# A change to a kernel

A Trainium2 kernel in raw Bass. Each change is traced through the code before it is run; then its result is given, and at the end why.

## The inputs

From the reference program:

~~~python
D_MODEL = 1024
BATCH = 1
SEQ = 256
DEPTH = 1
DEC_BATCH = 8
DEC_SEQ = 4
PAST_LEN = 1024
PAGE_SIZE = 128
ATTN_WIDTH = D_MODEL // 2
SSM_WIDTH = D_MODEL - ATTN_WIDTH
HEAD_DIM = 64
N_HEADS = ATTN_WIDTH // HEAD_DIM
DILATED_GROUPS = ((128, 1), (512, 4), (2048, 16))
MAX_WINDOW = max(w for w, _ in DILATED_GROUPS)
SSM_GROUP = 16
N_SSM_GROUPS = SSM_WIDTH // SSM_GROUP
SSM_STATE = 64
MIX_IN = 3 * ATTN_WIDTH + SSM_WIDTH
N_EXPERTS = 32
TOP_K = 4
D_FF = D_MODEL
SWIGLU_LIMIT = 7.0
SWIGLU_ALPHA = 1.702
MOE_BLOCK = 128
RMS_EPS = 1e-5
NEG_INF = -1e30
kernel_name = "hymba_dilated_s5_moe_step"
~~~

The reference program's inputs, by name, type and shape:

~~~text
x_prompt: float32 [1, 256, 1024]
x_sample: float32 [8, 4, 1024]
cache_k: float32 [1, 8, 1024, 8, 64]
cache_v: float32 [1, 8, 1024, 8, 64]
state_ssm_re: float32 [1, 8, 32, 64]
state_ssm_im: float32 [1, 8, 32, 64]
norm_mix_g: float32 [1, 1024]
w_in: float32 [1, 1024, 2048]
attn_out_norm_g: float32 [1, 512]
ssm_a_re: float32 [1, 32, 64]
ssm_a_im: float32 [1, 32, 64]
ssm_log_dt: float32 [1, 32]
ssm_b_re: float32 [1, 32, 64, 16]
ssm_b_im: float32 [1, 32, 64, 16]
ssm_c_re: float32 [1, 32, 16, 64]
ssm_c_im: float32 [1, 32, 16, 64]
ssm_d: float32 [1, 32, 16]
w_glu: float32 [1, 512, 512]
b_glu: float32 [1, 512]
ssm_out_norm_g: float32 [1, 512]
w_out: float32 [1, 1024, 1024]
norm_ffn_g: float32 [1, 1024]
w_router: float32 [1, 1024, 32]
b_router: float32 [1, 32]
w_moe1: float32 [1, 32, 1024, 2048]
b_moe1: float32 [1, 32, 2048]
w_moe2: float32 [1, 32, 1024, 1024]
b_moe2: float32 [1, 32, 1024]
norm_final_g: float32 [1024]
~~~

## The kernel

This version passes the check below. Parts that the changes do not touch are left out, as marked.

~~~python
from contextlib import ExitStack
import numpy as np
import concourse.bass as bass
from concourse import mybir
F32 = mybir.dt.float32
I32 = mybir.dt.int32
U32 = mybir.dt.uint32
ALU = mybir.AluOpType
ACT = mybir.ActivationFunctionType
AX = mybir.AxisListType.X
P = 128
D = 1024
J = D // P
SEQ, NB, NSEQ = 256, 8, 4
NS = NB * NSEQ
NTOK = SEQ + NS
TILES = [(0, P), (P, P), (SEQ, NS)]
H, HD = 8, 64
SCALE = HD ** -0.5
PAST = 1024
NEXP, TOPK, DFF = 32, 4, 1024
CAP = 64
CHUNKS = -(-NTOK // CAP)
NI = 16
HALF = SEQ // 2
EPS = 1e-5
ALPHA, LIMIT = 1.702, 7.0
NEG = -1e30
TWO_PI = 6.283185307179586
TP_HI = 6.28125
TP_LO = TWO_PI - TP_HI
ROUND = 1.5 * 2.0 ** 23
PI_IN = 3.1415925
G_A = 0.7978845608028654 * 2.0
G_B = 0.044715
C_ID, C_TRI, C_BP, C_BS, C_IOTA, C_GM = 0, 128, 256, 640, 1472, 1792
C_ALL = 1920
def window_bias(delta):
    n = (((delta >= 0) & (delta <= 128)).astype(int)
         + ((delta >= 0) & (delta <= 512) & (delta % 4 == 0))
         + ((delta >= 0) & (delta <= 2048) & (delta % 16 == 0)))
    return np.where(n > 0, np.log(np.maximum(n, 1)), NEG)
def constants():
# ... lines 44 to 55 left out
        at = C_BS + 512 + 160 * half
# ... lines 57 to 60 left out
    c[:, C_IOTA:C_IOTA + 320] = np.arange(320)
    c[:, C_GM:C_GM + P] = (f // 16) % 2 == p // 64
    return c
def decoder_step(nc, I, O):
    with ExitStack() as ctx:
        def sb(name, shape, dt=F32):
            return ctx.enter_context(nc.sbuf_tensor(name, shape, dt))
        def sem(name):
            return ctx.enter_context(nc.semaphore(name))
        ring = sb("ring", [P, 6, 4096])
        w_in = ring[:, 0:4, :].rearrange("p s n -> p (s n)").rearrange("p (g j n) -> p g j n", g=4, j=J)
# ... lines 72 to 75 left out
        con = sb("con", [P, C_ALL])
        ident = con[:, C_ID:C_ID + P]
        tri = con[:, C_TRI:C_TRI + P]
        iota = con[:, C_IOTA:C_IOTA + 320]
        gmask = con[:, C_GM:C_GM + P]
        x = sb("x", [P, 3, D])
        accT = sb("accT", [P, J, NTOK])
        uni = sb("uni", [P, 8704])
# ... lines 84 to 88 left out
        xe = uni[:, o:o + 512].rearrange("p (j s) -> p j s", j=J)
        act_in = uni[:, o + 512:o + 1536].rearrange("p (b g m s) -> p b g m s", b=2, g=2, m=4)
        sig = uni[:, o + 1536:o + 2048].rearrange("p (b m s) -> p b m s", b=2, m=4)
        mid = uni[:, o + 2048:o + 2560].rearrange("p (b m s) -> p b m s", b=2, m=4)
        yT = uni[:, o + 2560:o + 3072]
        y = uni[0:CAP, o + 3072:o + 4096]
        sel = uni[:, o + 4096:o + 4288].rearrange("p (t s) -> p t s", t=3)
        selg = uni[:, o + 4288:o + 4480].rearrange("p (t s) -> p t s", t=3)
        selT = uni[0:CAP, o + 4480:o + 4768]
        b1T = uni[:, o + 4768:o + 5280].rearrange("p (e m) -> p e m", e=NEXP)
        posm = uni[:, o + 5280:o + 5376].rearrange("p (e t) -> p e t", e=NEXP)
        gate = uni[:, o + 5376:o + 5472].rearrange("p (e t) -> p e t", e=NEXP)
        tmp = sb("tmp", [P, 4096])
# ... lines 102 to 110 left out
        b1_rows = tmp[0:NEXP, 0:2048]
        b2_rows = tmp[0:NEXP, 2048:3072]
        g_row = tmp[:, 3072:4096]
        kv_rows = sb("kv_rows", [P, 2, 3, 512])
        aT = sb("aT", [P, 4, NTOK])
        yS = sb("yS", [P, 4, NTOK])
        w_glu = sb("w_glu", [P, 4, 512])
        par = sb("par", [P, 256])
        ld = sb("ld", [P, 4])
        prm = sb("prm", [P, 24, NI])
        PA_LR, PA_LI, PA_RD, PA_TH, PA_R, PA_C, PA_S, PA_AR, PA_AI, PA_FR, PA_FI = range(11)
        s5 = ring[:, 4:6, :].rearrange("p s n -> p (s n)")
        s5_at = [0]
        def s5_buf(n):
            s5_at[0] += n
            return s5[:, s5_at[0] - n:s5_at[0]]
# ... lines 127 to 153 left out
        gT = sb("gT", [NEXP, NTOK])
# ... lines 155 to 159 left out
        ps = ctx.enter_context(nc.psum_tensor("ps", [P, 8, 512], F32))
        names = """x con prm win0 win1 wglu wout late gff gfi b1 kload0 kload1 vload0 vload1 vload2 vload3
# ... lines 162 to 164 left out
            gel1 gel2 gg glu_ps glu sq sqA ssq ms2 rt2 mix wo_ps x2 ss3 ms3 rt3 h hT_ps hT lg rout posps posm cntr gT_ps gT b2ps acc0 b1T_ps b1T
            init wfree sel gath xe selT_ps selT mm1 glin sgm midr mm2 yTr y_ps yr comb acc chain_a chain_v chain_p swc gex ysv
            fin_ps x3 ss4 ms4 rt4 yfin""".split()
        S = {n: sem("s_" + n) for n in names}
        s_w = [sem(f"s_w{k}") for k in range(6)]
        NPRM = 17
        def bc(ap, shape):
            return ap.broadcast_to(shape)
        block = ctx.enter_context(nc.Block())
        def piece(e, k):
            if k < 4:
                src = I["w_moe1"][0, e, :, :] if isinstance(e, int) else I["w_moe1"][0, bass.ds(e, 1), :, :].rearrange("a d f -> (a d) f")
                return ring[:, k, :].rearrange("p (j n) -> p j n", j=2), src.rearrange("(p j) n -> p j n", j=J)[:, 2 * k:2 * k + 2, :]
            src = I["w_moe2"][0, e, :, :] if isinstance(e, int) else I["w_moe2"][0, bass.ds(e, 1), :, :].rearrange("a d f -> (a d) f")
            return ring[:, k, :].rearrange("p (m n) -> p m n", m=4), src.rearrange("(m q) n -> q m n", q=P)[:, 4 * (k - 4):4 * (k - 3), :]
        def run_experts(eng, chunk):
            done = eng.alloc_register()
            eng.reg_mov(done, 0)
            with eng.Fori(0, NEXP) as e:
                count = eng.value_load(cnt[0:1, bass.ds(e, 1)], min_val=0, max_val=NTOK)
                with eng.If(count > CAP):
                    with eng.Fori(1, CHUNKS) as c:
                        with eng.If(count > c * CAP):
                            chunk(eng.snap(done, min_val=0, max_val=NEXP * CHUNKS), e, c * CAP, False)
                            eng.reg_add(done, done, 1)
                chunk(eng.snap(done, min_val=0, max_val=NEXP * CHUNKS), e, 0, True)
                eng.reg_add(done, done, 1)
            return eng.snap(done, min_val=0, max_val=NEXP * CHUNKS)
        @block.sync
        def _(sp):
# ... lines 195 to 203 left out
            def load_cache(name, dst, b, sm):
                c = I[name][0, b].rearrange("r h e -> r (h e)")
                sp.dma_start(dst[:, 0:2048], c[512:1024].rearrange("(p j) n -> p (j n)", j=4)).then_inc(sm, 16)
                lo = c[0:512].rearrange("(i s) n -> s i n", s=16)
                for s in range(4):
                    sp.dma_start(dst[32 * s:32 * s + 32, 2048:2560], lo[s]).then_inc(sm, 16)
# ... lines 210 to 230 left out
            sp.dma_start(b1_rows, I["b_moe1"][0]).then_inc(S["b1"], 16)
            sp.dma_start(b2_rows, I["b_moe2"][0]).then_inc(S["b1"], 16)
            sp.dma_start(g_row, I["norm_ffn_g"].broadcast_to([P, D])).then_inc(S["gff"], 16)
            for k in range(4):
                sp.dma_start(*piece(0, k)).then_inc(s_w[k], 16)
            sp.wait_ge(S["wo_ps"], 3)
            for k in range(4, 6):
                sp.dma_start(*piece(0, k)).then_inc(s_w[k], 16)
            sp.wait_ge(S["h"], 3)
            sp.dma_start(g_row, I["norm_final_g"].rearrange("(a d) -> a d", a=1).broadcast_to([P, D])).then_inc(S["gfi"], 16)
            with sp.Fori(1, NEXP) as e:
                for k in range(6):
                    sp.wait_ge(S["wfree"], e * 6 + (k - 5))
                    sp.dma_start(*piece(e, k)).then_inc(s_w[k], 16)
# ... lines 245 to 248 left out
        @block.gpsimd
        def _(pool):
            chain = [0]
            def link(ins):
                chain[0] += 1
                ins.then_inc(S["chain_p"], 1)
                pool.wait_ge(S["chain_p"], chain[0])
            tt = pool.tensor_tensor
            pool.wait_ge(S["exps"], 1)
            link(pool.tensor_copy(e_tab[:, 0, :, 0:1], prm[:, PA_C, :].unsqueeze(2)))
            link(pool.tensor_copy(e_tab[:, 1, :, 0:1], prm[:, PA_S, :].unsqueeze(2)))
            m = 1
            while m < HALF:
                re, im = e_tab[:, 0, :, 0:m], e_tab[:, 1, :, 0:m]
                cr = bc(e_tab[:, 0, :, m - 1:m], [P, NI, m])
                ci = bc(e_tab[:, 1, :, m - 1:m], [P, NI, m])
                t1, t2 = e_tmp[:, 0, :, 0:m], e_tmp[:, 1, :, 0:m]
                link(tt(t1, re, cr, ALU.mult))
                link(tt(t2, im, ci, ALU.mult))
                link(tt(e_tab[:, 0, :, m:2 * m], t1, t2, ALU.subtract))
                link(tt(t1, re, ci, ALU.mult))
                link(tt(t2, im, cr, ALU.mult))
                ins = tt(e_tab[:, 1, :, m:2 * m], t1, t2, ALU.add)
                m *= 2
                if m < HALF:
                    link(ins)
            ins.then_inc(S["etab"], 1)
            pool.wait_ge(S["etab"], 1)
            for i in range(NI):
                b = i % 2
                er, ei = e_tab[:, 0, i, :], e_tab[:, 1, i, :]
                pool.wait_ge(S["g1"], i + 1)
                if i >= 1:
                    pool.wait_ge(S["hhi"], i)
                if i >= 2:
                    pool.wait_ge(S["yps"], i - 1)
                gr, gi = ssm_g[:, b, 0, 1, :], ssm_g[:, b, 1, 1, :]
                tt(ssm_p[:, 0, :], gr, er, ALU.mult)
                tt(ssm_p[:, 1, :], gi, er, ALU.mult)
                tt(ssm_p[:, 2, :], gi, ei, ALU.mult)
                link(tt(ssm_p[:, 3, :], gr, ei, ALU.mult))
                tt(ssm_h[:, b, 0, HALF:], ssm_p[:, 0, :], ssm_p[:, 2, :], ALU.subtract)
                tt(ssm_h[:, b, 1, HALF:], ssm_p[:, 1, :], ssm_p[:, 3, :], ALU.add).then_inc(S["hhi"], 1)
                pool.wait_ge(S["hhi"], i + 1)
                ins = pool.tensor_copy(hf[:, :, i:i + 1], ssm_h[:, b, :, SEQ - 1:SEQ])
            ins.then_inc(S["hfin"], 1)
        @block.scalar
        def _(act):
            chain = [0]
            def link(ins):
                chain[0] += 1
                ins.then_inc(S["chain_a"], 1)
                act.wait_ge(S["chain_a"], chain[0])
            def small(dst, src):
                act.dma_start(dst, src).then_inc(S["prm"], 16)
            A = act.activation
# ... lines 305 to 399 left out
            for j in range(1, J, 2):
                act.wait_ge(S["hT_ps"], j + 1)
                A(accT[:, j, :], ps[:, j, 0:NTOK], ACT.Copy).then_inc(S["xT_a"], 1)
            for t, (_, n) in enumerate(TILES):
                act.wait_ge(S["rout"], t + 1)
                A(top[0:n, t, 12:16], top[0:n, t, 8:12], ACT.Exp, accum_out=top[0:n, t, 20:21]).then_inc(S["gex"], 1)
            act.wait_ge(S["gT_ps"], 1)
            A(gT[:, :], ps[0:NEXP, 4, 0:NTOK], ACT.Copy).then_inc(S["gT"], 1)
            act.wait_ge(S["b1T_ps"], 1)
            for gl in range(2):
                for hf_ in range(2):
                    src = ps[:, 5, 256 * gl + 128 * hf_:256 * gl + 128 * hf_ + 128].rearrange("p (m e) -> p e m", m=4)
                    ins = A(b1T[:, :, 8 * hf_ + 4 * gl:8 * hf_ + 4 * gl + 4], src, ACT.Copy)
            ins.then_inc(S["b1T"], 1)
            for j in range(J):
                act.wait_ge(S["b2ps"], j + 1)
                A(accT[:, j, :], ps[:, 6 + j % 2, 0:NTOK], ACT.Copy).then_inc(S["acc0"], 1)
            def chunk(n, e, first, last):
                act.wait_ge(S["gath"], n + 1)
                A(xe, ps[:, 0, :].rearrange("p (j s) -> p j s", j=J), ACT.Copy).then_inc(S["xe"], 1)
                act.wait_ge(S["selT_ps"], n + 2)
                A(selT, ps[0:CAP, 4, 0:NTOK], ACT.Copy).then_inc(S["selT"], 1)
                for b in range(2):
                    act.wait_ge(S["glin"], n * 2 + (b + 1))
                    A(sig[:, b], act_in[:, b, 0], ACT.Sigmoid, scale=ALPHA).then_inc(S["sgm"], 1)
                act.wait_ge(S["mm2"], n + 1)
                A(yT, ps[:, 3, :], ACT.Copy).then_inc(S["yTr"], 1)
                act.wait_ge(S["y_ps"], n + 1)
                A(y.rearrange("p (a n) -> p a n", a=2), ps[0:CAP, 5:7, :], ACT.Copy).then_inc(S["yr"], 1)
            act.wait_ge(S["cntr"], 1)
            run_experts(act, chunk)
            for t, (_, n) in enumerate(TILES):
# ... lines 432 to 437 left out
        def _(dve):
            chain = [0]
            def link(ins):
                chain[0] += 1
                ins.then_inc(S["chain_v"], 1)
                dve.wait_ge(S["chain_v"], chain[0])
            tt, ts, stt = dve.tensor_tensor, dve.tensor_scalar, dve.scalar_tensor_tensor
            dve.memset(ones[:, :], 1.0)
            dve.memset(xb[:, :, :], 0.0)
            dve.memset(st[:, :], 1.0)
            dve.memset(qbd[:, :, :, :], 0.0).then_inc(S["init"], 1)
            dve.wait_ge(S["prm"], 16 * NPRM)
            dve.wait_ge(S["dt"], 1)
            dtb = bc(ld[0:NI, 0:2].unsqueeze(2), [NI, 2, 64])
            tt(st_out[0:NI, 0, :].rearrange("p (g n) -> p g n", g=2), par[0:NI, 0:P].rearrange("p (g n) -> p g n", g=2), dtb, ALU.mult)
# ... lines 453 to 656 left out
                dve.tensor_copy(top[0:n, t, 16:20], tidx[0:n, t, 0:4]).then_inc(S["rout"], 1)
            for t, (_, n) in enumerate(TILES):
# ... lines 659 to 665 left out
                link(dve.tensor_reduce(rt_s[0:n, t, 2, :], o2.rearrange("p k e -> p e k"), AX, ALU.add))
                dve.tensor_copy(gate[0:n, :, t], rt_s[0:n, t, 2, :]).then_inc(S["posm"], 1)
            dve.wait_ge(S["posps"], 1)
            for t, (_, n) in enumerate(TILES):
                link(stt(rt_s[0:n, t, 3, :], ps[0:n, 1, 32 * t:32 * t + 32], 1.0, rt_s[0:n, t, 1, :], ALU.add, ALU.mult))
                link(ts(posm[0:n, :, t], rt_s[0:n, t, 3, :], -1.0, None, ALU.add))
            dve.memset(y, 0.0).then_inc(S["yr"], 1)
            dve.memset(selT, 0.0).then_inc(S["selT"], 1)
            dve.tensor_copy(cnt[:, :], ps[:, 1, 96:128]).then_inc(S["cntr"], 1)
            def add_back(n):
                for j in range(J):
                    dve.wait_ge(S["comb"], n * J + (j + 1))
                    tt(accT[:, j, :], accT[:, j, :], ps[:, 5 + j % 2, 0:NTOK], ALU.add).then_inc(S["acc"], 1)
            def chunk(n, e, first, last):
                dve.wait_ge(S["selT_ps"], n + 1)
                ib = bc(iota[:, bass.ds(first, CAP)].unsqueeze(1), [P, 3, CAP])
                pb = bc(posm[:, bass.ds(e, 1), :].rearrange("p e t -> p (e t)").unsqueeze(2), [P, 3, CAP])
                gb = bc(gate[:, bass.ds(e, 1), :].rearrange("p e t -> p (e t)").unsqueeze(2), [P, 3, CAP])
                tt(sel, ib, pb, ALU.is_equal).then_inc(S["sel"], 1)
                dve.wait_ge(S["sel"], n * 2 + 1)
                tt(selg, sel, gb, ALU.mult).then_inc(S["sel"], 1)
                add_back(n)
                for b in range(2):
                    dve.wait_ge(S["mm1"], n * 2 + (b + 1))
                    bb = bc(b1T[:, bass.ds(e, 1), 8 * b:8 * b + 8].rearrange("p e m -> p (e m)").unsqueeze(2), [P, 8, CAP])
                    av = act_in[:, b].rearrange("p g m s -> p (g m) s")
                    tt(av, ps[:, 1 + b, :].rearrange("p (m s) -> p m s", m=8), bb, ALU.add).then_inc(S["swc"], 1)
                    dve.wait_ge(S["swc"], n * 4 + (1 + 2 * b))
                    ts(act_in[:, b, 0], act_in[:, b, 0], LIMIT, None, ALU.min).then_inc(S["glin"], 1)
                    ts(act_in[:, b, 1], act_in[:, b, 1], LIMIT, -LIMIT, ALU.min, ALU.max)
                    dve.wait_ge(S["sgm"], n * 2 + (b + 1))
                    tt(sig[:, b], sig[:, b], act_in[:, b, 0], ALU.mult).then_inc(S["swc"], 1)
                    dve.wait_ge(S["swc"], n * 4 + (2 + 2 * b))
                    stt(mid[:, b], act_in[:, b, 1], 1.0, sig[:, b], ALU.add, ALU.mult).then_inc(S["midr"], 1)
            dve.wait_ge(S["cntr"], 1)
            dve.wait_ge(S["acc0"], J)
            dve.wait_ge(S["b1T"], 1)
            total = run_experts(dve, chunk)
# ... lines 704 to 718 left out
        def _(pe):
# ... lines 720 to 773 left out
            def c_h(i):
                blk, q = i // 4, 32 * (i % 4)
                if blk >= 2 and i % 4 == 0:
                    pe.wait_ge(S["yS_ready"], blk - 1)
                pe.wait_ge(S["hlo"], i + 1)
                pe.wait_ge(S["hhi"], i + 1)
                for r in range(2):
                    ins = mm(ps[q:q + 32, 2 + blk % 2, 0:SEQ], cT[:, r, P * blk + q:P * blk + q + 32], ssm_h[:, i % 2, r, :],
                             start=(r == 0), stop=(r == 1), skip_group_check=True)
                ins.then_inc(S["yps"], 1)
# ... lines 784 to 918 left out
            for t, (t0, n) in enumerate(TILES):
                for j in range(J):
                    ins = mm(ps[0:n, 0, 32 * t:32 * t + 32], accT[:, j, t0:t0 + n], wr[:, j, :], start=(j == 0), stop=(j == J - 1))
                ins.then_inc(S["lg"], 1)
            pe.wait_ge(S["b1"], 32)
            for m in range(16):
                ins = tp(ps[:, 5, 32 * m:32 * m + 32], b1_rows[:, P * m:P * m + P], ident[0:NEXP, 0:NEXP])
            ins.then_inc(S["b1T_ps"], 1)
            pe.wait_ge(S["posm"], 3)
            for t, (t0, n) in enumerate(TILES):
                for u in range(t + 1):
# ... lines 930 to 932 left out
            for u in range(3):
                m = TILES[u][1]
                ins = mm(ps[:, 1, 96:128], ones[0:m, :], rt_s[0:m, u, 1, :], start=(u == 0), stop=(u == 2))
                if u == 0:
                    ins.then_inc(S["selT_ps"], 1)
            ins.then_inc(S["posps"], 1)
            for t, (t0, n) in enumerate(TILES):
                ins = tp(ps[0:NEXP, 4, t0:t0 + n], rt_s[0:n, t, 2, :], ident[0:n, 0:n])
            ins.then_inc(S["gT_ps"], 1)
            pe.wait_ge(S["gT"], 1)
            for j in range(J):
                if j >= 2:
                    pe.wait_ge(S["acc0"], j - 1)
                mm(ps[:, 6 + j % 2, 0:NTOK], b2_rows[:, P * j:P * j + P], gT[:, :], start=True, stop=True).then_inc(S["b2ps"], 1)
            pe.wait_ge(S["cntr"], 1)
            pe.wait_ge(S["acc0"], J)
            pe.wait_ge(S["b1T"], 1)
            def scatter(n):
                for j in range(J):
                    if j >= 2:
                        pe.wait_ge(S["acc"], n * J + (j - 1))
                    mm(ps[:, 5 + j % 2, 0:NTOK], y[:, P * j:P * j + P], selT, start=True, stop=True).then_inc(S["comb"], 1)
            def chunk(n, e, first, last):
                pe.wait_ge(S["sel"], n * 2 + 2)
                for j in range(J):
                    for t, (t0, k) in enumerate(TILES):
                        ins = mm(ps[:, 0, CAP * j:CAP * j + CAP], h[0:k, t, j::J], sel[0:k, t, :], start=(t == 0), stop=(t == 2))
                ins.then_inc(S["gath"], 1)
                pe.wait_ge(S["yr"], n + 1)
                pe.wait_ge(S["selT"], n + 1)
                scatter(n)
                for t, (t0, k) in enumerate(TILES):
                    ins = tp(ps[0:CAP, 4, t0:t0 + k], selg[0:k, t, :], ident[0:k, 0:k])
                ins.then_inc(S["selT_ps"], 1)
                pe.wait_ge(S["xe"], n + 1)
                def up(k, b):
                    for j in (2 * k, 2 * k + 1):
                        for g in range(2):
                            for m in range(4):
                                col = (j % 2) * 2048 + DFF * g + P * (4 * b + m)
                                at = CAP * (4 * g + m)
                                ins = mm(ps[:, 1 + b, at:at + CAP], ring[:, k, col:col + P], xe[:, j, :],
                                         start=(j == 0 and g == 0 and m == 0), stop=(j == J - 1), skip_group_check=True)
                    return ins
                for k in range(3):
                    pe.wait_ge(s_w[k], e * 16 + 16)
                    up(k, 0)
                    ins = up(k, 1)
                    if last:
                        ins.then_inc(S["wfree"], 1)
                pe.wait_ge(s_w[3], e * 16 + 16)
                up(3, 0).then_inc(S["mm1"], 1)
                up(3, 1).then_inc(S["mm1"], 1)
                for b in range(2):
                    pe.wait_ge(s_w[4 + b], e * 16 + 16)
                    pe.wait_ge(S["midr"], n * 2 + (b + 1))
                    for m in range(4):
                        for j in range(J):
                            ins = mm(ps[:, 3, CAP * j:CAP * j + CAP], ring[:, 4 + b, D * m + P * j:D * m + P * j + P], mid[:, b, m, :],
                                     start=(b == 0 and m == 0 and j == 0), stop=(b == 1 and m == 3), skip_group_check=True)
                        if last and b == 0 and m == 0:
                            ins.then_inc(S["wfree"], 1)
                    if last and b == 0:
                        ins.then_inc(S["wfree"], 1)
                ins.then_inc(S["mm2"], 1)
                pe.wait_ge(S["yTr"], n + 1)
                pe.wait_ge(S["acc"], n * J + J)
                for j in range(J):
                    op = mm if j == 0 else tp
                    ins = op(ps[0:CAP, 5 + j // 4, P * (j % 4):P * (j % 4) + P], yT[:, CAP * j:CAP * j + CAP], ident)
                    if last and j == 0:
                        ins.then_inc(S["wfree"], 1)
                ins.then_inc(S["y_ps"], 1)
            total = run_experts(pe, chunk)
            pe.wait_ge(S["yr"], total + 1)
            pe.wait_ge(S["selT"], total + 1)
            scatter(total)
            pe.wait_ge(S["acc"], total * J + J)
# ... lines 1011 to 1014 left out
_INS = """x_prompt x_sample cache_k cache_v state_ssm_re state_ssm_im norm_mix_g w_in attn_out_norm_g
    ssm_a_re ssm_a_im ssm_log_dt ssm_b_re ssm_b_im ssm_c_re ssm_c_im ssm_d w_glu b_glu ssm_out_norm_g
    w_out norm_ffn_g w_router b_router w_moe1 b_moe1 w_moe2 b_moe2 norm_final_g""".split()
_OUTS = [("y_p", (1, SEQ, D)), ("y_s", (NB, NSEQ, D)), ("k_p", (1, 1, SEQ, H, HD)), ("v_p", (1, 1, SEQ, H, HD)),
         ("re_p", (1, 1, 32, 64)), ("im_p", (1, 1, 32, 64)), ("k_s", (1, NB, NSEQ, H, HD)), ("v_s", (1, NB, NSEQ, H, HD)),
         ("re_s", (1, NB, 32, 64)), ("im_s", (1, NB, 32, 64))]
def kernel(**inputs):
# ... lines 1022 to 1026 left out
    arrays, ins, outs = {}, {}, {}
    for name in _INS + ["con"]:
        a = constants() if name == "con" else _np.ascontiguousarray(inputs[name])
        arrays[f"in_{name}_dram"] = a
        ins[name] = nc.dram_tensor(f"in_{name}_dram", a.shape, _mybir.dt.from_np(a.dtype), kind="ExternalInput").ap()
    for name, shape in _OUTS:
        outs[name] = nc.dram_tensor(f"out_{name}_dram", shape, _mybir.dt.float32, kind="ExternalOutput").ap()
# ... lines 1034 to 1037 left out
~~~

## The check

Each version is built for the chip and then run in the instruction-level simulator with its race detector on. The run must end, and the outputs must be finite and agree with the reference within bounds. A version can fail by a data race, a semaphore race, a deadlock, NaN or inf, wrong values, a read of memory that it has not written, or a refusal by the build. The simulator fills memory that was never written with NaN and refuses most reads of bytes that still belong to an earlier tile.

## Change 1, to the kernel above

~~~diff
--- before.py
+++ after.py
@@ -5,6 +5,7 @@
 F32 = mybir.dt.float32
 I32 = mybir.dt.int32
 U32 = mybir.dt.uint32
+FR = mybir.dt.float32r
 ALU = mybir.AluOpType
 ACT = mybir.ActivationFunctionType
 AX = mybir.AxisListType.X
@@ -19,7 +20,7 @@
 SCALE = HD ** -0.5
 PAST = 1024
 NEXP, TOPK, DFF = 32, 4, 1024
-CAP = 64
+CAP = 128
 CHUNKS = -(-NTOK // CAP)
 NI = 16
 HALF = SEQ // 2
@@ -33,8 +34,9 @@
 PI_IN = 3.1415925
 G_A = 0.7978845608028654 * 2.0
 G_B = 0.044715
-C_ID, C_TRI, C_BP, C_BS, C_IOTA, C_GM = 0, 128, 256, 640, 1472, 1792
-C_ALL = 1920
+NPIECE = 12
+C_ID, C_TRI, C_BP, C_BS, C_IOTA, C_GM = 0, 128, 256, 640, 1472, 1856
+C_ALL = 1984
 def window_bias(delta):
     n = (((delta >= 0) & (delta <= 128)).astype(int)
          + ((delta >= 0) & (delta <= 512) & (delta % 4 == 0))
@@ -58,7 +60,7 @@
         s = np.arange(NS)[None, :]
         same = (half * 4 + p // 32) == s // NSEQ
         c[:, at + P:at + 160] = np.where(same, window_bias(qpos - (PAST + s % NSEQ)), NEG)
-    c[:, C_IOTA:C_IOTA + 320] = np.arange(320)
+    c[:, C_IOTA:C_IOTA + 384] = np.arange(384)
     c[:, C_GM:C_GM + P] = (f // 16) % 2 == p // 64
     return c
 def decoder_step(nc, I, O):
@@ -68,6 +70,9 @@
         def sem(name):
             return ctx.enter_context(nc.semaphore(name))
         ring = sb("ring", [P, 6, 4096])
+        ring_at = nc.sbuf_base - 6 * 4096 * 4
+        tmp = sb("tmp", [P, 4096])
+        ring_w = ring[:, 0:3, :].rearrange("p s n -> p (s n)").rearrange("p (s n) -> p s n", s=6)
         w_in = ring[:, 0:4, :].rearrange("p s n -> p (s n)").rearrange("p (g j n) -> p g j n", g=4, j=J)
         kv = ring[:, 0:4, :].rearrange("p s n -> p (s n)")
         k_cache = kv[:, 0:2 * 2560].rearrange("p (s n) -> p s n", s=2)
@@ -76,7 +81,7 @@
         con = sb("con", [P, C_ALL])
         ident = con[:, C_ID:C_ID + P]
         tri = con[:, C_TRI:C_TRI + P]
-        iota = con[:, C_IOTA:C_IOTA + 320]
+        iota = con[:, C_IOTA:C_IOTA + 384]
         gmask = con[:, C_GM:C_GM + P]
         x = sb("x", [P, 3, D])
         accT = sb("accT", [P, J, NTOK])
@@ -86,19 +91,18 @@
         e_tab = uni[:, 4608:8704].rearrange("p (r i t) -> p r i t", r=2, i=NI)
         h = uni[:, 0:3072].rearrange("p (t d) -> p t d", t=3)
         o = 3072
-        xe = uni[:, o:o + 512].rearrange("p (j s) -> p j s", j=J)
-        act_in = uni[:, o + 512:o + 1536].rearrange("p (b g m s) -> p b g m s", b=2, g=2, m=4)
-        sig = uni[:, o + 1536:o + 2048].rearrange("p (b m s) -> p b m s", b=2, m=4)
-        mid = uni[:, o + 2048:o + 2560].rearrange("p (b m s) -> p b m s", b=2, m=4)
-        yT = uni[:, o + 2560:o + 3072]
-        y = uni[0:CAP, o + 3072:o + 4096]
-        sel = uni[:, o + 4096:o + 4288].rearrange("p (t s) -> p t s", t=3)
-        selg = uni[:, o + 4288:o + 4480].rearrange("p (t s) -> p t s", t=3)
-        selT = uni[0:CAP, o + 4480:o + 4768]
-        b1T = uni[:, o + 4768:o + 5280].rearrange("p (e m) -> p e m", e=NEXP)
-        posm = uni[:, o + 5280:o + 5376].rearrange("p (e t) -> p e t", e=NEXP)
-        gate = uni[:, o + 5376:o + 5472].rearrange("p (e t) -> p e t", e=NEXP)
-        tmp = sb("tmp", [P, 4096])
+        sel = uni[:, o:o + 384].rearrange("p (t s) -> p t s", t=3)
+        selg = uni[:, o + 384:o + 768].rearrange("p (t s) -> p t s", t=3)
+        selT = uni[:, o + 768:o + 1056]
+        glu_b = uni[:, o + 1056:o + 1568]
+        sig = uni[:, o + 1568:o + 2080]
+        lin = uni[:, o + 2080:o + 3104].rearrange("p (b n) -> p b n", b=2)
+        mid = uni[:, o + 3104:o + 4128].rearrange("p (b n) -> p b n", b=2)
+        posm = uni[:, o + 4128:o + 4224].rearrange("p (e t) -> p e t", e=NEXP)
+        gate = uni[:, o + 4224:o + 4320].rearrange("p (e t) -> p e t", e=NEXP)
+        y = uni[:, o + 4320:o + 5344]
+        b2_rows = uni[0:NEXP, o + 4320:o + 5344]
+        g_row = con[:, C_BP:C_BP + D]
         e_tmp = tmp[:, 0:2048].rearrange("p (a i t) -> p a i t", a=2, i=NI)
         scb = tmp[:, 0:768].rearrange("p (b n) -> p b n", b=2)
         prb = tmp[:, 768:1536].rearrange("p (b n) -> p b n", b=2)
@@ -108,13 +112,19 @@
         p_s = tmp[:, 1440:2112]
         p_T = tmp[:, 2112:2880]
         kT_s = tmp[:, 2880:3904].rearrange("p (b n) -> p b n", b=2)
-        b1_rows = tmp[0:NEXP, 0:2048]
-        b2_rows = tmp[0:NEXP, 2048:3072]
-        g_row = tmp[:, 3072:4096]
         kv_rows = sb("kv_rows", [P, 2, 3, 512])
+        b1b = kv_rows[:, :, :, :].rearrange("p a t n -> p (a t n)")[:, 0:2 * DFF]
+        yS = sb("yS", [P, 4, NTOK])
+        y_at = nc.sbuf_base - 4 * NTOK * 4
         aT = sb("aT", [P, 4, NTOK])
-        yS = sb("yS", [P, 4, NTOK])
         w_glu = sb("w_glu", [P, 4, 512])
+        KB = 1024
+        w_hi = nc.alloc_sbuf_tensor_at("w_hi", [P, 4, 2048], FR, offset=ring_at + 48 * KB)
+        w_lo = nc.alloc_sbuf_tensor_at("w_lo", [P, 4, 2048], FR, offset=ring_at + 80 * KB)
+        xe_hi = nc.alloc_sbuf_tensor_at("xe_hi", [P, J, CAP], FR, offset=y_at)
+        xe_lo = nc.alloc_sbuf_tensor_at("xe_lo", [P, J, CAP], FR, offset=y_at + 4 * KB)
+        mt_hi = nc.alloc_sbuf_tensor_at("mt_hi", [P, J, CAP], FR, offset=y_at + 8 * KB)
+        mt_lo = nc.alloc_sbuf_tensor_at("mt_lo", [P, J, CAP], FR, offset=y_at + 12 * KB)
         par = sb("par", [P, 256])
         ld = sb("ld", [P, 4])
         prm = sb("prm", [P, 24, NI])
@@ -151,6 +161,7 @@
         sqa = uni[:, 5760:6912].rearrange("p (b t) -> p b t", b=4)
         sqs = uni[:, 6912:8064].rearrange("p (b t) -> p b t", b=4)
         st = sb("st", [P, 96])
+        mark = sb("mark", [P, 8])
         gT = sb("gT", [NEXP, NTOK])
         rt_s = sb("rt_s", [P, 3, 6, NEXP])
         top = sb("top", [P, 3, 32])
@@ -162,8 +173,9 @@
             out ss ms rt xn rows dt prmT exps sin red crev xT_ps xT_d xT_a proj proj_ev etab fdone bT_ps bT
             bu bu_used hlo g1 hhi yps yblk bus_ps bus hs ysps yS_ready kvr_ps kvr qbd s_ps nm ex pn pt_ps pt o_ps aT
             kt_ps ktA ktD st_ps stE ts_ps nms exs pns pts_ps pts pv aTs sto_ps sto hfin sfin
-            gel1 gel2 gg glu_ps glu sq sqA ssq ms2 rt2 mix wo_ps x2 ss3 ms3 rt3 h hT_ps hT lg rout posps posm cntr gT_ps gT b2ps acc0 b1T_ps b1T
-            init wfree sel gath xe selT_ps selT mm1 glin sgm midr mm2 yTr y_ps yr comb acc chain_a chain_v chain_p swc gex ysv
+            gel1 gel2 gg glu_ps glu sq sqA ssq ms2 rt2 mix wo_ps x2 ss3 ms3 rt3 h hT_ps hT lg rout posps posm cntr gT_ps gT b2ps acc0
+            init sel gath xe_hi xe_lo selT_ps selT glin sgm midr mt_ps mt_hi mt_lo yr comb acc chain_a chain_v chain_p swc gex ysv
+            w_hi w_lo_v w_lo_p w_used b1b b2 zero
             fin_ps x3 ss4 ms4 rt4 yfin""".split()
         S = {n: sem("s_" + n) for n in names}
         s_w = [sem(f"s_w{k}") for k in range(6)]
@@ -172,11 +184,19 @@
             return ap.broadcast_to(shape)
         block = ctx.enter_context(nc.Block())
         def piece(e, k):
-            if k < 4:
-                src = I["w_moe1"][0, e, :, :] if isinstance(e, int) else I["w_moe1"][0, bass.ds(e, 1), :, :].rearrange("a d f -> (a d) f")
-                return ring[:, k, :].rearrange("p (j n) -> p j n", j=2), src.rearrange("(p j) n -> p j n", j=J)[:, 2 * k:2 * k + 2, :]
-            src = I["w_moe2"][0, e, :, :] if isinstance(e, int) else I["w_moe2"][0, bass.ds(e, 1), :, :].rearrange("a d f -> (a d) f")
-            return ring[:, k, :].rearrange("p (m n) -> p m n", m=4), src.rearrange("(m q) n -> q m n", q=P)[:, 4 * (k - 4):4 * (k - 3), :]
+            if k < 8:
+                src = I["w_moe1"][0, bass.ds(e, 1), :, :].rearrange("a (p j) (g b n) -> (a p) j b g n", j=J, g=2, b=2)
+                j, b = 2 * (k % 4), k // 4
+                return ring_w[:, k % 6, :].rearrange("p (j g n) -> p j g n", j=2, g=2), src[:, j:j + 2, b]
+            src = I["w_moe2"][0, bass.ds(e, 1), :, :].rearrange("a (m q) n -> q (a m) n", q=P)
+            return ring_w[:, k % 6, :].rearrange("p (m n) -> p m n", m=2), src[:, 2 * (k - 8):2 * (k - 7), :]
+        LO_P = [1, 4, 7, 10]
+        LO_V = [k for k in range(NPIECE) if k not in LO_P]
+        def wait_low(eng, n, k, back=0):
+            if k in LO_P:
+                eng.wait_ge(S["w_lo_p"], n * 4 + (2 + LO_P.index(k) + 1 - back // 3))
+            else:
+                eng.wait_ge(S["w_lo_v"], n * 8 + (4 + LO_V.index(k) + 1 - 2 * back // 3))
         def run_experts(eng, chunk):
             done = eng.alloc_register()
             eng.reg_mov(done, 0)
@@ -228,20 +248,34 @@
             for r, nm in enumerate(("re_s", "im_s")):
                 sp.dma_start(O[nm].rearrange("a b (i g) n -> (a b i) (g n)", g=2), st_out[:, 2 + r, :]).then_inc(S["out"], 16)
             sp.wait_ge(S["pv"], 2)
-            sp.dma_start(b1_rows, I["b_moe1"][0]).then_inc(S["b1"], 16)
-            sp.dma_start(b2_rows, I["b_moe2"][0]).then_inc(S["b1"], 16)
             sp.dma_start(g_row, I["norm_ffn_g"].broadcast_to([P, D])).then_inc(S["gff"], 16)
-            for k in range(4):
+            for k in range(6):
                 sp.dma_start(*piece(0, k)).then_inc(s_w[k], 16)
-            sp.wait_ge(S["wo_ps"], 3)
-            for k in range(4, 6):
-                sp.dma_start(*piece(0, k)).then_inc(s_w[k], 16)
+            sp.wait_ge(S["ssq"], 1)
+            sp.dma_start(b2_rows, I["b_moe2"][0]).then_inc(S["b2"], 16)
             sp.wait_ge(S["h"], 3)
             sp.dma_start(g_row, I["norm_final_g"].rearrange("(a d) -> a d", a=1).broadcast_to([P, D])).then_inc(S["gfi"], 16)
-            with sp.Fori(1, NEXP) as e:
-                for k in range(6):
-                    sp.wait_ge(S["wfree"], e * 6 + (k - 5))
-                    sp.dma_start(*piece(e, k)).then_inc(s_w[k], 16)
+            sp.wait_ge(S["cntr"], 1)
+            sp.wait_ge(S["out"], 16 * 8)
+            following = sp.alloc_register()
+            sp.reg_mov(following, 0)
+            def weights(n, e, first, last):
+                sp.wait_ge(S["midr"], n * 2 + 1)
+                sp.dma_start(b1b, I["b_moe1"][0, bass.ds(e, 1), :].broadcast_to([P, 2 * DFF])).then_inc(S["b1b"], 16)
+                for k in range(6, 12):
+                    wait_low(sp, n, k, back=6)
+                    sp.dma_start(*piece(e, k)).then_inc(s_w[k % 6], 16)
+                def ahead(e):
+                    for k in range(6):
+                        wait_low(sp, n + 1, k, back=6)
+                        sp.dma_start(*piece(e, k)).then_inc(s_w[k], 16)
+                if last:
+                    sp.reg_add(following, following, 1)
+                    with sp.If(e < NEXP - 1):
+                        ahead(sp.snap(following, min_val=0, max_val=NEXP - 1))
+                else:
+                    ahead(e)
+            run_experts(sp, weights)
             sp.wait_ge(S["yfin"], 3)
             sp.dma_start(O["y_p"][0].rearrange("(t p) d -> p t d", p=P), x[:, 0:2, :]).then_inc(S["out"], 16)
             sp.dma_start(O["y_s"].rearrange("b t d -> (b t) d"), x[0:NS, 2, :]).then_inc(S["out"], 16)
@@ -292,6 +326,12 @@
                 pool.wait_ge(S["hhi"], i + 1)
                 ins = pool.tensor_copy(hf[:, :, i:i + 1], ssm_h[:, b, :, SEQ - 1:SEQ])
             ins.then_inc(S["hfin"], 1)
+            def low_parts(n, e, first, last):
+                for k in LO_P:
+                    pool.wait_ge(S["w_hi"], n * NPIECE + (k + 1))
+                    tt(w_lo[:, k % 4, :], ring_w[:, k % 6, :], w_hi[:, k % 4, :].bitcast(F32), ALU.subtract).then_inc(S["w_lo_p"], 1)
+            pool.wait_ge(S["cntr"], 1)
+            run_experts(pool, low_parts)
         @block.scalar
         def _(act):
             chain = [0]
@@ -405,29 +445,42 @@
                 A(top[0:n, t, 12:16], top[0:n, t, 8:12], ACT.Exp, accum_out=top[0:n, t, 20:21]).then_inc(S["gex"], 1)
             act.wait_ge(S["gT_ps"], 1)
             A(gT[:, :], ps[0:NEXP, 4, 0:NTOK], ACT.Copy).then_inc(S["gT"], 1)
-            act.wait_ge(S["b1T_ps"], 1)
-            for gl in range(2):
-                for hf_ in range(2):
-                    src = ps[:, 5, 256 * gl + 128 * hf_:256 * gl + 128 * hf_ + 128].rearrange("p (m e) -> p e m", m=4)
-                    ins = A(b1T[:, :, 8 * hf_ + 4 * gl:8 * hf_ + 4 * gl + 4], src, ACT.Copy)
-            ins.then_inc(S["b1T"], 1)
             for j in range(J):
                 act.wait_ge(S["b2ps"], j + 1)
                 A(accT[:, j, :], ps[:, 6 + j % 2, 0:NTOK], ACT.Copy).then_inc(S["acc0"], 1)
-            def chunk(n, e, first, last):
-                act.wait_ge(S["gath"], n + 1)
-                A(xe, ps[:, 0, :].rearrange("p (j s) -> p j s", j=J), ACT.Copy).then_inc(S["xe"], 1)
+            def rows_out(n):
+                act.wait_ge(S["w_used"], n * NPIECE + 4)
+                A(y.rearrange("p (a n) -> p a n", a=2), ps[:, 6:8, :], ACT.Copy).then_inc(S["yr"], 1)
+            def act_pass(n, e, first, last):
+                def high(*ks):
+                    for k in ks:
+                        act.wait_ge(s_w[k % 6], n * 32 + 16 * (k // 6 + 1))
+                        act.wait_ge(S["w_used"], n * NPIECE + (k + 1))
+                        A(w_hi[:, k % 4, :], ring_w[:, k % 6, :], ACT.Copy).then_inc(S["w_hi"], 1)
+                def mid_high(b):
+                    act.wait_ge(S["mt_ps"], n * 2 + (b + 1))
+                    A(mt_hi[:, 4 * b:4 * b + 4, :], ps[:, 4 + b, :].rearrange("p (m s) -> p m s", m=4), ACT.Copy).then_inc(S["mt_hi"], 1)
+                def sigmoid(b):
+                    act.wait_ge(S["glin"], n * 2 + (b + 1))
+                    A(sig, glu_b, ACT.Sigmoid, scale=ALPHA).then_inc(S["sgm"], 1)
+                high(0, 1)
+                rows_out(n)
+                for a in range(2):
+                    act.wait_ge(S["gath"], n * 2 + (a + 1))
+                    A(xe_hi[:, 4 * a:4 * a + 4, :], ps[:, 4 + a, :].rearrange("p (j s) -> p j s", j=4), ACT.Copy).then_inc(S["xe_hi"], 1)
+                high(2, 3, 4, 5, 6)
+                sigmoid(0)
+                high(7, 8, 9)
+                mid_high(0)
+                high(10)
+                sigmoid(1)
+                mid_high(1)
                 act.wait_ge(S["selT_ps"], n + 2)
-                A(selT, ps[0:CAP, 4, 0:NTOK], ACT.Copy).then_inc(S["selT"], 1)
-                for b in range(2):
-                    act.wait_ge(S["glin"], n * 2 + (b + 1))
-                    A(sig[:, b], act_in[:, b, 0], ACT.Sigmoid, scale=ALPHA).then_inc(S["sgm"], 1)
-                act.wait_ge(S["mm2"], n + 1)
-                A(yT, ps[:, 3, :], ACT.Copy).then_inc(S["yTr"], 1)
-                act.wait_ge(S["y_ps"], n + 1)
-                A(y.rearrange("p (a n) -> p a n", a=2), ps[0:CAP, 5:7, :], ACT.Copy).then_inc(S["yr"], 1)
+                A(selT, ps[:, 2, 0:NTOK], ACT.Copy).then_inc(S["selT"], 1)
+                high(11)
             act.wait_ge(S["cntr"], 1)
-            run_experts(act, chunk)
+            total = run_experts(act, act_pass)
+            rows_out(total)
             for t, (_, n) in enumerate(TILES):
                 act.wait_ge(S["x3"], t + 1)
                 ins = A(h[0:n, t, :], x[0:n, t, :], ACT.Square, accum_out=st[0:n, 60 + t:61 + t])
@@ -446,6 +499,8 @@
             dve.memset(xb[:, :, :], 0.0)
             dve.memset(st[:, :], 1.0)
             dve.memset(qbd[:, :, :, :], 0.0).then_inc(S["init"], 1)
+            for c, (what, count) in enumerate((("w_lo_v", 4), ("w_lo_p", 2), ("w_used", 4), ("midr", 1), ("acc", 1))):
+                dve.memset(mark[:, c:c + 1], 1.0).then_inc(S[what], count)
             dve.wait_ge(S["prm"], 16 * NPRM)
             dve.wait_ge(S["dt"], 1)
             dtb = bc(ld[0:NI, 0:2].unsqueeze(2), [NI, 2, 64])
@@ -669,38 +724,59 @@
             for t, (_, n) in enumerate(TILES):
                 link(stt(rt_s[0:n, t, 3, :], ps[0:n, 1, 32 * t:32 * t + 32], 1.0, rt_s[0:n, t, 1, :], ALU.add, ALU.mult))
                 link(ts(posm[0:n, :, t], rt_s[0:n, t, 3, :], -1.0, None, ALU.add))
-            dve.memset(y, 0.0).then_inc(S["yr"], 1)
+            dve.wait_ge(S["x2"], 3)
+            dve.memset(ps[:, 6:8, :], 0.0).then_inc(S["zero"], 1)
             dve.memset(selT, 0.0).then_inc(S["selT"], 1)
             dve.tensor_copy(cnt[:, :], ps[:, 1, 96:128]).then_inc(S["cntr"], 1)
             def add_back(n):
                 for j in range(J):
                     dve.wait_ge(S["comb"], n * J + (j + 1))
-                    tt(accT[:, j, :], accT[:, j, :], ps[:, 5 + j % 2, 0:NTOK], ALU.add).then_inc(S["acc"], 1)
-            def chunk(n, e, first, last):
+                    tt(accT[:, j, :], accT[:, j, :], ps[:, j % 2, 0:NTOK], ALU.add).then_inc(S["acc"], 1)
+            def dve_pass(n, e, first, last):
+                def low(*ks):
+                    for k in ks:
+                        dve.wait_ge(S["w_hi"], n * NPIECE + (k + 1))
+                        tt(w_lo[:, k % 4, :], ring_w[:, k % 6, :], w_hi[:, k % 4, :].bitcast(F32), ALU.subtract).then_inc(S["w_lo_v"], 1)
+                def mid_low(b):
+                    dve.wait_ge(S["mt_hi"], n * 2 + (b + 1))
+                    tt(mt_lo[:, 4 * b:4 * b + 4, :], ps[:, 4 + b, :].rearrange("p (m s) -> p m s", m=4), mt_hi[:, 4 * b:4 * b + 4, :].bitcast(F32),
+                       ALU.subtract).then_inc(S["mt_lo"], 1)
+                def swiglu(b):
+                    dve.wait_ge(S["w_used"], n * NPIECE + (4 + 4 * (b + 1)))
+                    tt(glu_b, ps[:, 2 * b, :], b1b[:, 512 * b:512 * b + 512], ALU.add)
+                    tt(lin[:, b], ps[:, 2 * b + 1, :], b1b[:, DFF + 512 * b:DFF + 512 * b + 512], ALU.add).then_inc(S["swc"], 1)
+                    dve.wait_ge(S["swc"], n * 4 + (1 + 2 * b))
+                    ts(glu_b, glu_b, LIMIT, None, ALU.min).then_inc(S["glin"], 1)
+                    ts(lin[:, b], lin[:, b], LIMIT, -LIMIT, ALU.min, ALU.max)
+                    dve.wait_ge(S["sgm"], n * 2 + (b + 1))
+                    tt(sig, sig, glu_b, ALU.mult).then_inc(S["swc"], 1)
+                    dve.wait_ge(S["swc"], n * 4 + (2 + 2 * b))
+                    stt(mid[:, b], lin[:, b], 1.0, sig, ALU.add, ALU.mult).then_inc(S["midr"], 1)
                 dve.wait_ge(S["selT_ps"], n + 1)
                 ib = bc(iota[:, bass.ds(first, CAP)].unsqueeze(1), [P, 3, CAP])
                 pb = bc(posm[:, bass.ds(e, 1), :].rearrange("p e t -> p (e t)").unsqueeze(2), [P, 3, CAP])
                 gb = bc(gate[:, bass.ds(e, 1), :].rearrange("p e t -> p (e t)").unsqueeze(2), [P, 3, CAP])
                 tt(sel, ib, pb, ALU.is_equal).then_inc(S["sel"], 1)
+                low(0)
+                for a in range(2):
+                    dve.wait_ge(S["xe_hi"], n * 2 + (a + 1))
+                    tt(xe_lo[:, 4 * a:4 * a + 4, :], ps[:, 4 + a, :].rearrange("p (j s) -> p j s", j=4), xe_hi[:, 4 * a:4 * a + 4, :].bitcast(F32),
+                       ALU.subtract).then_inc(S["xe_lo"], 1)
                 dve.wait_ge(S["sel"], n * 2 + 1)
                 tt(selg, sel, gb, ALU.mult).then_inc(S["sel"], 1)
+                low(2, 3, 5, 6)
+                dve.wait_ge(S["b1b"], n * 16 + 16)
+                swiglu(0)
+                low(8)
+                low(9)
+                mid_low(0)
+                swiglu(1)
+                mid_low(1)
                 add_back(n)
-                for b in range(2):
-                    dve.wait_ge(S["mm1"], n * 2 + (b + 1))
-                    bb = bc(b1T[:, bass.ds(e, 1), 8 * b:8 * b + 8].rearrange("p e m -> p (e m)").unsqueeze(2), [P, 8, CAP])
-                    av = act_in[:, b].rearrange("p g m s -> p (g m) s")
-                    tt(av, ps[:, 1 + b, :].rearrange("p (m s) -> p m s", m=8), bb, ALU.add).then_inc(S["swc"], 1)
-                    dve.wait_ge(S["swc"], n * 4 + (1 + 2 * b))
-                    ts(act_in[:, b, 0], act_in[:, b, 0], LIMIT, None, ALU.min).then_inc(S["glin"], 1)
-                    ts(act_in[:, b, 1], act_in[:, b, 1], LIMIT, -LIMIT, ALU.min, ALU.max)
-                    dve.wait_ge(S["sgm"], n * 2 + (b + 1))
-                    tt(sig[:, b], sig[:, b], act_in[:, b, 0], ALU.mult).then_inc(S["swc"], 1)
-                    dve.wait_ge(S["swc"], n * 4 + (2 + 2 * b))
-                    stt(mid[:, b], act_in[:, b, 1], 1.0, sig[:, b], ALU.add, ALU.mult).then_inc(S["midr"], 1)
+                low(11)
             dve.wait_ge(S["cntr"], 1)
             dve.wait_ge(S["acc0"], J)
-            dve.wait_ge(S["b1T"], 1)
-            total = run_experts(dve, chunk)
+            total = run_experts(dve, dve_pass)
             add_back(total)
             for t, (_, n) in enumerate(TILES):
                 dve.wait_ge(S["fin_ps"], t + 1)
@@ -920,10 +996,6 @@
                 for j in range(J):
                     ins = mm(ps[0:n, 0, 32 * t:32 * t + 32], accT[:, j, t0:t0 + n], wr[:, j, :], start=(j == 0), stop=(j == J - 1))
                 ins.then_inc(S["lg"], 1)
-            pe.wait_ge(S["b1"], 32)
-            for m in range(16):
-                ins = tp(ps[:, 5, 32 * m:32 * m + 32], b1_rows[:, P * m:P * m + P], ident[0:NEXP, 0:NEXP])
-            ins.then_inc(S["b1T_ps"], 1)
             pe.wait_ge(S["posm"], 3)
             for t, (t0, n) in enumerate(TILES):
                 for u in range(t + 1):
@@ -940,74 +1012,87 @@
                 ins = tp(ps[0:NEXP, 4, t0:t0 + n], rt_s[0:n, t, 2, :], ident[0:n, 0:n])
             ins.then_inc(S["gT_ps"], 1)
             pe.wait_ge(S["gT"], 1)
+            pe.wait_ge(S["b2"], 16)
             for j in range(J):
                 if j >= 2:
                     pe.wait_ge(S["acc0"], j - 1)
                 mm(ps[:, 6 + j % 2, 0:NTOK], b2_rows[:, P * j:P * j + P], gT[:, :], start=True, stop=True).then_inc(S["b2ps"], 1)
             pe.wait_ge(S["cntr"], 1)
             pe.wait_ge(S["acc0"], J)
-            pe.wait_ge(S["b1T"], 1)
-            def scatter(n):
+            def sum_back(n):
+                pe.wait_ge(S["yr"], n + 1)
+                pe.wait_ge(S["selT"], n + 1)
                 for j in range(J):
                     if j >= 2:
-                        pe.wait_ge(S["acc"], n * J + (j - 1))
-                    mm(ps[:, 5 + j % 2, 0:NTOK], y[:, P * j:P * j + P], selT, start=True, stop=True).then_inc(S["comb"], 1)
-            def chunk(n, e, first, last):
+                        pe.wait_ge(S["acc"], n * J + j)
+                    mm(ps[:, j % 2, 0:NTOK], y[:, P * j:P * j + P], selT, start=True, stop=True).then_inc(S["comb"], 1)
+            def pe_pass(n, e, first, last):
+                def three(out, x_hi, x_lo, w, start, stop):
+                    for c, o in enumerate(out):
+                        mm(o, x_hi, w[0][c], start=start, stop=False)
+                    for c, o in enumerate(out):
+                        mm(o, x_hi, w[1][c], start=False, stop=False)
+                    for c, o in enumerate(out):
+                        ins = mm(o, x_lo, w[0][c], start=False, stop=stop)
+                    return ins
+                def first_product(k):
+                    wait_low(pe, n, k)
+                    b = k // 4
+                    for jj in range(2):
+                        j = 2 * (k % 4) + jj
+                        w = [[t[:, k % 4, 1024 * jj + 512 * g:1024 * jj + 512 * g + 512] for g in range(2)] for t in (w_hi, w_lo)]
+                        ins = three([ps[:, 2 * b + g, :] for g in range(2)], xe_hi[:, j, :], xe_lo[:, j, :], w, j == 0, j == J - 1)
+                    ins.then_inc(S["w_used"], 1)
+                def mid_transposed(b):
+                    pe.wait_ge(S["midr"], n * 2 + (b + 2))
+                    for m in range(4):
+                        op = mm if m == 0 else tp
+                        ins = op(ps[:, 4 + b, CAP * m:CAP * m + CAP], mid[:, b, P * m:P * m + P], ident)
+                    ins.then_inc(S["mt_ps"], 1)
+                def second_product(k):
+                    wait_low(pe, n, k)
+                    for mm_ in range(2):
+                        m = 2 * (k - 8) + mm_
+                        w = [[t[:, k % 4, 1024 * mm_ + 512 * c:1024 * mm_ + 512 * c + 512] for c in range(2)] for t in (w_hi, w_lo)]
+                        ins = three([ps[:, 6 + c, :] for c in range(2)], mt_hi[:, m, :], mt_lo[:, m, :], w, m == 0, m == J - 1)
+                    ins.then_inc(S["w_used"], 1)
+                pe.wait_ge(S["sel"], n * 2 + 1)
+                for a in range(2):
+                    for j in range(4 * a, 4 * a + 4):
+                        for t, (t0, k) in enumerate(TILES):
+                            ins = mm(ps[:, 4 + a, CAP * (j % 4):CAP * (j % 4) + CAP], h[0:k, t, j::J], sel[0:k, t, :], start=(t == 0), stop=(t == 2))
+                    ins.then_inc(S["gath"], 1)
+                pe.wait_ge(S["xe_lo"], n * 2 + 1)
+                pe.wait_ge(S["acc"], n * J + 1)
+                first_product(0)
+                first_product(1)
+                pe.wait_ge(S["xe_lo"], n * 2 + 2)
+                first_product(2)
+                first_product(3)
+                pe.wait_ge(S["selT"], n + 1)
+                first_product(4)
+                first_product(5)
+                first_product(6)
+                mid_transposed(0)
+                first_product(7)
+                pe.wait_ge(S["mt_lo"], n * 2 + 1)
+                pe.wait_ge(S["yr"], n + 1)
+                second_product(8)
+                second_product(9)
+                mid_transposed(1)
+                sum_back(n)
                 pe.wait_ge(S["sel"], n * 2 + 2)
-                for j in range(J):
-                    for t, (t0, k) in enumerate(TILES):
-                        ins = mm(ps[:, 0, CAP * j:CAP * j + CAP], h[0:k, t, j::J], sel[0:k, t, :], start=(t == 0), stop=(t == 2))
-                ins.then_inc(S["gath"], 1)
-                pe.wait_ge(S["yr"], n + 1)
-                pe.wait_ge(S["selT"], n + 1)
-                scatter(n)
                 for t, (t0, k) in enumerate(TILES):
-                    ins = tp(ps[0:CAP, 4, t0:t0 + k], selg[0:k, t, :], ident[0:k, 0:k])
+                    op = mm if t == 0 else tp
+                    ins = op(ps[:, 2, t0:t0 + k], selg[0:k, t, :], ident[0:k, 0:k])
                 ins.then_inc(S["selT_ps"], 1)
-                pe.wait_ge(S["xe"], n + 1)
-                def up(k, b):
-                    for j in (2 * k, 2 * k + 1):
-                        for g in range(2):
-                            for m in range(4):
-                                col = (j % 2) * 2048 + DFF * g + P * (4 * b + m)
-                                at = CAP * (4 * g + m)
-                                ins = mm(ps[:, 1 + b, at:at + CAP], ring[:, k, col:col + P], xe[:, j, :],
-                                         start=(j == 0 and g == 0 and m == 0), stop=(j == J - 1), skip_group_check=True)
-                    return ins
-                for k in range(3):
-                    pe.wait_ge(s_w[k], e * 16 + 16)
-                    up(k, 0)
-                    ins = up(k, 1)
-                    if last:
-                        ins.then_inc(S["wfree"], 1)
-                pe.wait_ge(s_w[3], e * 16 + 16)
-                up(3, 0).then_inc(S["mm1"], 1)
-                up(3, 1).then_inc(S["mm1"], 1)
-                for b in range(2):
-                    pe.wait_ge(s_w[4 + b], e * 16 + 16)
-                    pe.wait_ge(S["midr"], n * 2 + (b + 1))
-                    for m in range(4):
-                        for j in range(J):
-                            ins = mm(ps[:, 3, CAP * j:CAP * j + CAP], ring[:, 4 + b, D * m + P * j:D * m + P * j + P], mid[:, b, m, :],
-                                     start=(b == 0 and m == 0 and j == 0), stop=(b == 1 and m == 3), skip_group_check=True)
-                        if last and b == 0 and m == 0:
-                            ins.then_inc(S["wfree"], 1)
-                    if last and b == 0:
-                        ins.then_inc(S["wfree"], 1)
-                ins.then_inc(S["mm2"], 1)
-                pe.wait_ge(S["yTr"], n + 1)
-                pe.wait_ge(S["acc"], n * J + J)
-                for j in range(J):
-                    op = mm if j == 0 else tp
-                    ins = op(ps[0:CAP, 5 + j // 4, P * (j % 4):P * (j % 4) + P], yT[:, CAP * j:CAP * j + CAP], ident)
-                    if last and j == 0:
-                        ins.then_inc(S["wfree"], 1)
-                ins.then_inc(S["y_ps"], 1)
-            total = run_experts(pe, chunk)
-            pe.wait_ge(S["yr"], total + 1)
-            pe.wait_ge(S["selT"], total + 1)
-            scatter(total)
-            pe.wait_ge(S["acc"], total * J + J)
+                pe.wait_ge(S["mt_lo"], n * 2 + 2)
+                second_product(10)
+                second_product(11)
+            pe.wait_ge(S["zero"], 1)
+            total = run_experts(pe, pe_pass)
+            sum_back(total)
+            pe.wait_ge(S["acc"], total * J + (J + 1))
             for t, (t0, n) in enumerate(TILES):
                 for j in range(J):
                     ins = tp(ps[0:n, 2 * t + j // 4, P * (j % 4):P * (j % 4) + P], accT[:, j, t0:t0 + n], ident)
~~~

### Trace

1. Hunks in order.
 - Constants: `CAP` 64→128, so `CHUNKS` is 3; `FR` is new; the iota grows to 384 and `C_ALL` to 1984.
 - SBUF: `tmp` moves behind `ring`; `ring_w` gives six 8 KiB slots; the `uni` layout is redone; `g_row` moves into `con`; `b1b` lies over `kv_rows`; `w_hi`, `w_lo`, `xe_*` and `mt_*` are placed at fixed offsets; `mark` is new.
 - Semaphores: `w_hi`, `w_lo_v`, `w_lo_p`, `w_used`, `zero`, `b2` and others are added.
 - SP: 12 pieces per pass through `weights`. Pool: `low_parts`. ACT: `act_pass`.
 - DVE: `mark` memsets that prime semaphores, `dve.memset(ps[:, 6:8, :], 0.0)` in place of the memset of `y`, and `dve_pass`.
 - PE: the b1 transposes go, a `b2` wait comes, and `pe_pass` is new on banks 0 to 7.

2. Placement. `ring` is 96 KiB with `tmp` (16 KiB) directly after it. `w_hi` covers 48–80 KiB and `w_lo` covers 80–112 KiB, which ends exactly where `tmp` ends. `ring_w` covers 0–48 KiB. The four `xe`/`mt` tensors need 16384 B from `y_at`; yS 4608 + aT 4608 + w_glu 8192 = 17408 B. The last `uni` index is 3072+5344 = 8416, below 8704. The iota slice reaches 256+128 = 384. Net growth is under 1 KiB.

3. Do SP's slot waits name the right piece? `LO_V` is [0,2,3,5,6,8,9,11].
 - k=6, n=0: `w_lo_v` ≥ 4+5-4 = 5; less the priming 4 that is one real increment, piece 0.
 - k=7: `w_lo_p` ≥ 2+3-2 = 3; less the priming 2 that is one, piece 1.
 - k=11: `w_lo_v` ≥ 8, four real increments, piece 5.
 - `ahead`, k=0: ≥ 8(n+1)+1, real 8n+5, piece 6. k=5: real 8n+8, piece 11.
 All name the piece six earlier. ACT's `s_w` wait of `n * 32 + 16 * (k // 6 + 1)` matches two loads per slot per pass. At e=31 `sp.If(e < NEXP - 1)` skips the prefetch.

4. `w_hi`/`w_lo` reuse: ACT waits `w_used` ≥ 12n+k+1, which less the priming 4 means piece k-4 is consumed. The low writers wait on `w_hi`, so they inherit that order. The last pass has the same arithmetic with a larger n.

5. Does a pass deadlock? ACT's `high(2..6)` needs pieces up to 2 used and SP's piece 6, which needs `low(0)`. PE's `first_product(0..3)` needs lows 0–3 and `xe_lo`. `swiglu(0)` waits real `w_used` 12n+4 and b1b; SP's b1b load waits `midr` 2n+1, met by the priming 1 at n=0. `mid_transposed(0)` follows `first_product(6)`, whose `low(6)` precedes `swiglu(0)` on DVE. `second_product(8)` needs `mt_lo` and `low(8)`, and ACT's `high(9)` needs piece 5 used. `high(10)` needs piece 6, `sigmoid(1)` needs `swiglu(1)` after piece 7, and `high(11)` needs piece 7. No cycle is found.

6. PSUM inside a pass.
 - Banks 0/1: `first_product(0)` waits `acc` ≥ 8n+1, which with the priming 1 means all prior adds. `sum_back` writes them after `midr` 2n+3, so `swiglu(0)` has read them.
 - Bank 2: the selT transposes follow `mid_transposed(1)`; `first_product(4)` waits `selT` n+1.
 - Banks 4/5: the gather follows the previous pass's `mt_lo` waits.
 - Banks 6/7: `second_product(8)` waits `yr` n+1, after `rows_out(n)`.
 These hold.

7. `y` and `selT`: `rows_out(n)` waits `w_used` ≥ 12n+4, that is all products of pass n-1, and `sum_back(n-1)` stands ahead of products 10 and 11 on PE, where the Trainium skill (TensorE page) says matmuls complete in program order. So `y` is free. At n=0 `y` comes from banks 6/7, and ACT's `cntr` wait stands behind DVE's memset in DVE order.

8. Banks 6/7 before the loop. DVE runs
 `dve.wait_ge(S["posps"], 1)`, three pairs of linked `stt`/`ts`, `dve.wait_ge(S["x2"], 3)`, then `dve.memset(ps[:, 6:8, :], 0.0).then_inc(S["zero"], 1)`.
 PE, after incrementing `posps`, transposes into bank 4 and increments `gT_ps`, then runs `pe.wait_ge(S["gT"], 1)`, `pe.wait_ge(S["b2"], 16)` and
 `mm(ps[:, 6 + j % 2, 0:NTOK], b2_rows[...], gT[:, :], ...)`.
 ACT copies these banks to `accT` after `b2ps`.
 Question: what orders the memset against these matmuls and copies?

9. Possible edges into the matmuls. `gT` comes from ACT after `gT_ps`, which is PE's own increment. ACT's earlier waits there, `rout` and `hT_ps`, concern work ahead of the memset. `b2` comes from SP after `ssq`, earlier work of the mixing phase. From `posps` on, PE waits for nothing that DVE increments at or after the memset. `pe.wait_ge(S["zero"], 1)` and `pe.wait_ge(S["cntr"], 1)` both come after the eight b2 matmuls have been issued.

10. Possible edges into the memset. `posps` is incremented before the gT transposes and the b2 matmuls. `x2` belongs to the output projection residual, before `h` and the router, so it covers only earlier use of the banks. DVE waits for `acc0` only later, just before `run_experts`. Neither direction is ordered. The lines of this stretch are printed on all three engines; the left-out lines 930–932 lie inside PE's loop before `posps`.

11. Effect. With n=0, PE may be writing bank 6 while DVE is clearing both banks, or ACT may be reading bank 6 meanwhile. The PSUM page of the Trainium skill says two engines on one bank and quadrant at once raise `PSUM_COLLISION`; the memset covers all 128 partitions of both banks. If the memset lands between a matmul and ACT's copy, `accT` also loses its bias term. The removed code cleared `y` in SBUF, so this access to banks 6/7 is new.

12. Remaining places. The b2 load overlaps `sqs` (6912–8064 against 7392–8416); SP waits `ssq`, and its producer is left out, so this stays unsettled. The `out` count of `16 * 8` also rests on left-out lines. The float32r operands are written under their own FR dtype by ACT, DVE and Pool, and Pool's low part reads SBUF only. The `b1T` waits are gone together with their producers.

13. Weighing: the expert loop's counts close. The memset of banks 6 and 7 has no order against the b2 matmuls and ACT's reads, and this pair is met before the expert loop begins. The forecast is a data race on PSUM banks 6 and 7; wrong values in `accT` are a lesser possibility on some schedules.

Verdict before the run: it fails with a data race (chance of passing: 7 in 100).

### Result

The version failed with a data race.

~~~text
PsumBankConflict: PSUM bank conflict (core 0): DVE WRITE(ps) and the earlier PE WRITE(ps) both use PSUM bank 6, partitions 0-31, and nothing orders them: the earlier instruction is PE instruction #1079 and engine DVE is only synchronized with PE instructions through #1075.
Prior Instruction I-3870 :  PE Matmult wait:S[s_b2]>=16 out=[dt.float32@ps_set+3072:[[4096, 128], [1, 288]]] in=[dt.float32@gT_set:[[288, 32], [1, 288]], dt.float32@uni_set+7392:[[8704, 32], [1, 128]]] start_tensor_calc=True stop_tensor_calc=True tile_size=(32, 128) tile_position=(0, 0)  update:S[s_b2ps]++1
Current Instruction I-2173 : DVE Memset wait:S[s_x2]>=3 out=[dt.float32@ps_set+3072:[[4096, 128], [1, 1024]]] mode=Const constant=0  update:S[s_zero]++1
~~~

## Trying a fix

Steps 8 to 10 found this fault: DVE's memset I-2173 meets the b2 matmul I-3870, PE #1079, on bank 6, while `posps` vouches for PE only through #1075. The memset must wait for `acc0` at `J`, which covers all eight matmuls and ACT's reads.

~~~diff
--- before.py
+++ after.py
@@ -726,4 +726,5 @@
                 link(ts(posm[0:n, :, t], rt_s[0:n, t, 3, :], -1.0, None, ALU.add))
             dve.wait_ge(S["x2"], 3)
+            dve.wait_ge(S["acc0"], J)
             dve.memset(ps[:, 6:8, :], 0.0).then_inc(S["zero"], 1)
             dve.memset(selT, 0.0).then_inc(S["selT"], 1)
~~~

Each `acc0` increment follows ACT's wait on `b2ps`, so a count of `J` puts every b2 matmul and every copy before the memset. No circle forms: these need `gT`, `b2` and `b2ps`, while `cntr` is awaited only after them. Counts and space stay as they were. The expert loop's float32r products and two-engine low parts have not yet run, and a fault hidden there is the main risk; passing is still likelier. Chance of passing: 77 in 100.

The patched version passed the check.

The patch cures the fault in the simulator; it was not run on a chip. The pass also bears out the float32r and two-engine parts of the loop on the checked inputs. "Must wait" is too strong: that place is one choice. The memset could stand behind DVE's later `acc0` wait, now redundant, if ACT also waited for `zero`. With the patch, the clear of `selT` and the copy that increments `cntr` also follow ACT's copies.

## Why change 1 failed

The rule comes from the PSUM page of the Trainium skill: accesses by two engines to one bank and quadrant must be ordered, whatever bytes they touch. Before the change, DVE cleared `y` in SBUF and left banks 6 and 7 alone between `posps` and its `acc0` wait. On a chip, an overlap raises `PSUM_COLLISION`, and a clear between a b2 matmul and ACT's copy of its result would erase that bias term (not run).

The trace in hindsight. Steps 8 to 10 decided it, and they hold: the waits on both sides of the memset give no edge to or from the b2 matmuls. The words "With n=0" in step 11 are misplaced: the b2 matmuls come before the expert loop and belong to no pass, as step 13 says.

Step 12 left the b2 load over `sqs` and the `out` count of `16 * 8` unsettled, since both rest on left-out lines. The patched version keeps both as they were and passes, which supports them, and the loop's waits of step 5, without proving them. The lesser effect of step 11, a lost bias term in `accT`, was not seen in a run.

To carry over. When a clear moves from an SBUF tile to PSUM banks, list every other engine's use of those banks, reads and writes alike, and check that a wait, direct or through other waits, orders each use before or after the clear. A use that would overwrite zeros still needed has to come before the clear.
